# A change to a kernel

A Trainium2 kernel in raw Bass. Each change is traced through the code before it is run; then its result is given, and at the end why.

## The inputs

From the reference program:

~~~python
D_MODEL = 1024
BATCH = 1
SEQ = 2048
DEPTH = 1
ATT_HEADS = 8
ATT_KV_HEADS = 2
HEAD_DIM = 64
ATT_WIDTH = ATT_HEADS * HEAD_DIM
KV_WIDTH = ATT_KV_HEADS * HEAD_DIM
IDX_HEADS = 8
IDX_DIM = 64
TOPK_MAX = 256
Q_BLOCK = 128
ROPE_THETA = 500000.0
ROPE_FRACTION = 4
HG_HEADS = 4
HG_KDIM = 128
HG_VDIM = 128
HG_FWIDTH = HG_HEADS * HG_KDIM
HG_WIDTH = HG_HEADS * HG_VDIM
CHUNK = 64
MIX_WIDTH = ATT_WIDTH + HG_WIDTH
D_FF = ((-(-8 * D_MODEL // 3) + 255) // 256) * 256
NORM_EPS = 1e-6
IN_SPLITS = (ATT_WIDTH, KV_WIDTH, KV_WIDTH, IDX_HEADS * IDX_DIM, IDX_DIM, IDX_HEADS,
             HG_FWIDTH, HG_FWIDTH, HG_WIDTH, HG_WIDTH)
IN_WIDTH = sum(IN_SPLITS)
kernel_name = "hymba_dsa_hgrn2_sandwich_layer"
_drawn_inputs = setup_inputs
def setup_inputs(seed: int = 0) -> dict:
    key = jax.random.key(seed)
    ks = jax.random.split(key, 13)
    f32 = jnp.float32
    def w(k, shape, fan_in):
        return jax.random.normal(k, shape, f32) * (fan_in ** -0.5)
    def gain(k, shape):
        return 1.0 + 0.02 * jax.random.normal(k, shape, f32)
    return {
        "x": jax.random.normal(ks[0], (BATCH, SEQ, D_MODEL), f32),
        "norm_pre_mix": gain(ks[1], (DEPTH, D_MODEL)),
        "w_in": w(ks[2], (DEPTH, D_MODEL, IN_WIDTH), D_MODEL),
        "w_out": w(ks[3], (DEPTH, MIX_WIDTH, D_MODEL), MIX_WIDTH),
        "norm_post_mix": gain(ks[4], (DEPTH, D_MODEL)),
        "hg_lower_bound": jax.random.normal(ks[5], (DEPTH + 1, HG_FWIDTH), f32),
        "hg_out_norm": gain(ks[6], (DEPTH, HG_WIDTH)),
        "norm_pre_ffn": gain(ks[7], (DEPTH, D_MODEL)),
        "w_gate": w(ks[8], (DEPTH, D_MODEL, D_FF), D_MODEL),
        "w_up": w(ks[9], (DEPTH, D_MODEL, D_FF), D_MODEL),
        "w_down": w(ks[10], (DEPTH, D_FF, D_MODEL), D_FF),
        "norm_post_ffn": gain(ks[11], (DEPTH, D_MODEL)),
    }
def setup_inputs(seed=0):
    import zlib
    import numpy as np
    out = dict(_drawn_inputs(seed))
    spreads = {}
    factors = {'norm_post_mix': 3.496,
     'hg_out_norm': 3.459,
     'norm_pre_ffn': 3.443,
     'norm_post_ffn': 4.894}
    for name, (base, spread) in spreads.items():
        noise = np.random.default_rng([zlib.crc32(name.encode()), seed]).standard_normal(out[name].shape)
        drawn = base * np.exp(spread * noise) if base else spread * noise
        out[name] = __import__('jax').numpy.asarray(drawn.astype(out[name].dtype))
    for name, factor in factors.items():
        out[name] = (out[name] * factor).astype(out[name].dtype)
    return out
~~~

## The kernel

This version passes the check below. Parts that the changes do not touch are left out, as marked.

~~~python
from contextlib import ExitStack
import numpy as np
import concourse.bass as bass
from concourse import mybir
F32 = mybir.dt.float32
F32R = mybir.dt.float32r
BF16 = mybir.dt.bfloat16
ALU = mybir.AluOpType
ACT = mybir.ActivationFunctionType
AX_X = mybir.AxisListType.X
P = 128
T, D = 2048, 1024
NB = T // P
KD = D // P
HEADS, KV, HD = 8, 2, 64
# ... lines 16 to 20 left out
FF = 2816
NF = FF // P
# ... lines 23 to 27 left out
IN_W = sum(SPLITS)
# ... lines 29 to 31 left out
CW = 342
W_AT = [KD * sum(w for _, w in CHUNKS[:n]) for n in range(NC_IN)]
# ... lines 34 to 39 left out
SB = 512
NS = T // SB
TS = SB // P
def shape_constants():
# ... lines 44 to 48 left out
    for n, h in enumerate(LEVELS):
# ... lines 50 to 64 left out
        def sb(name, shape):
            return ctx.enter_context(nc.sbuf_tensor(name, shape, F32))
# ... lines 67 to 75 left out
def turned_rows(g, eng, link, kept, rt, b):
    eng.wait_ge(kept.row_in[b % 2], 16 * (b // 2 + 1))
    r = kept.row[:, b % 2, :]
    for c0, n_heads in ((Q0, HEADS + KV), (QI0, IH + 1)):
        x = r[:, c0:c0 + n_heads * HD].rearrange("p (h d) -> p h d", d=HD)
        x1, x2 = x[:, :, 0:ROPE], x[:, :, ROPE:2 * ROPE]
        cos = kept.rope[:, b, 0:1, :].broadcast_to([P, n_heads, ROPE])
        sin = kept.rope[:, b, 1:2, :].broadcast_to([P, n_heads, ROPE])
        for n, (xx, cs) in enumerate(((x1, cos), (x2, sin), (x2, cos), (x1, sin))):
# ... lines 85 to 88 left out
def project_hgrn_phase(nc, a, proj_d, mix_d, kept):
# ... lines 90 to 95 left out
    for n, (s, col) in enumerate(chunks):
# ... lines 97 to 104 left out
    for c in range(1, len(chunks)):
        if chunks[c][0] != chunks[c - 1][0]:
            for i, (load, norm) in enumerate(((-20, -11), (-18, -9), (-16, -7), (-4, -2))):
                e = len(tiles)
                tiles.append(4 * chunks[c][0] + i)
                turned_after[4 * c - 4 + i] = e
                normed_at[4 * c + norm] = e
                loaded_at.setdefault(4 * c + load, []).append(e)
                uses_tile[4 * c + i] = e
    NT = len(tiles)
    with ExitStack() as ctx:
        def sb(name, shape, dt=F32):
            return ctx.enter_context(nc.sbuf_tensor(name, shape, dt))
        def psum(name, shape):
            return ctx.enter_context(nc.psum_tensor(name, shape, F32))
        def sem(name):
            return ctx.enter_context(nc.semaphore("p_" + name))
        h_hi = sb("h_hi", [P, KD, 4 * P], F32R)
        h_lo = sb("h_lo", [P, KD, 4 * P], F32R)
        w_raw = sb("w_raw", [P, KD * CW])
        w_hi = sb("w_hi", [P, 2, KD * CW], F32R)
        w_lo = sb("w_lo", [P, 2, KD * CW], F32R)
        stage = sb("stage", [P, 2, 2, CW])
        xt = kept.xt
        gain = sb("gain_in", [P, D])
        ident = kept.ident
# ... lines 131 to 168 left out
        w_in = [sem("w_in0"), sem("w_in1")]
# ... lines 170 to 173 left out
        w_hi_ready, w_lo_ready = sem("w_hi_ready"), sem("w_lo_ready")
# ... lines 175 to 188 left out
        def enter(key, who):
            use[key] = len(reader)
            reader.append(who)
        def enter_turns(first, end):
            for n in range(first, end):
# ... lines 194 to 198 left out
        for b in range(NB):
            ends = [begin[b]] + [slot_end(b, k) for k in range(SLOTS)]
            for k, what in enumerate((("hqk", "tail"), ("decay0",), ("decay1",), ("level0",), ("decay2",),
# ... lines 202 to 233 left out
        def _(sp):
# ... lines 235 to 238 left out
            def load_w(c, u):
                if c >= 1:
                    sp.wait_ge(w_lo_ready, 2 * (c - 1) + u + 1)
                at, half = W_AT[chunks[c][1]], KD // 2 * width(c)
                sp.dma_start(w_raw[:, half_of(c, u)], a["w_in"][:, at + u * half:at + (u + 1) * half]).then_inc(w_in[u], 16)
            def store(n):
# ... lines 245 to 247 left out
                rows = proj_d[t * P:(t + 2) * P, c0:c0 + w].rearrange("(i p) e -> p i e", p=P)
                sp.dma_start(rows, stage[:, n // 2 % 2, :, 0:w]).then_inc(stored[n // 2 % 2], 16)
            def load_row(b):
# ... lines 251 to 254 left out
                sp.dma_start(row[:, b % 2, :], proj_d[b * P:(b + 1) * P, HQ0:IN_W]).then_inc(row_in[b % 2], 16)
# ... lines 256 to 272 left out
            for n in range(0, NPROD, 2):
                for e in loaded_at.get(n, []):
# ... lines 275 to 280 left out
                if n == 148:
                    wait_pair_full(sp, ("xT", NT - 1))
                    sp.dma_start(kept.causal[:], a["c_causal"]).then_inc(kept.const_in, 16)
                    sp.dma_start(kept.rope[:], a["c_rope"]).then_inc(kept.const_in, 16)
                    for b in range(2):
                        sp.dma_start(kept.row[:, b, 0:HQ0], proj_d[b * P:(b + 1) * P, 0:HQ0]).then_inc(kept.row_in[b], 16)
# ... lines 287 to 291 left out
        def _(pool):
# ... lines 293 to 300 left out
            def dense(first, end):
                for n in range(first, end):
# ... lines 303 to 321 left out
        def _(act):
# ... lines 323 to 334 left out
            def next_hi(c, u):
                act.wait_ge(w_in[u], 16 * (c + 1))
                e = half_of(c, u)
                s.activation(w_hi[:, c % 2, e], w_raw[:, e], ACT.Copy).then_inc(w_hi_ready, 1)
# ... lines 339 to 347 left out
            def dense(first, end):
                for n in range(first, end):
# ... lines 350 to 392 left out
            def store_mix(b):
                act.wait_ge(hg_half, b + 1)
                act.dma_start(mix_d[b * P:(b + 1) * P, ATT:D], mix[:]).then_inc(mix_stored, 16)
# ... lines 396 to 439 left out
        def _(dve):
# ... lines 441 to 451 left out
            def w_low(c, u):
                dve.wait_ge(w_hi_ready, 2 * c + u + 1)
                e = half_of(c, u)
                v.tensor_tensor(w_lo[:, c % 2, e], w_raw[:, e], w_hi[:, c % 2, e].bitcast(F32), ALU.subtract)\
                 .then_inc(w_lo_ready, 1)
            def dense(first, end):
                for n in range(first, end):
# ... lines 459 to 585 left out
            dve.wait_ge(kept.const_in, 2 * 16)
            scratch = decay[:].rearrange("p a m t -> p (a m t)")[:, 0:4 * (KV + HEADS) * ROPE]
            turned_rows(v, dve, link, kept, scratch.rearrange("p (n h d) -> p n h d", n=4, d=ROPE), 0)
# ... lines 589 to 591 left out
        def _(pe):
# ... lines 593 to 599 left out
            def product(n):
# ... lines 601 to 607 left out
                for k in range(KD):
                    if i == 0 and k % (KD // 2) == 0:
                        pe.wait_ge(w_lo_ready, 2 * c + k // (KD // 2) + 1)
                    at = k // (KD // 2) * KD // 2 * CW + k % (KD // 2) * w
                    e = slice(at, at + w)
                    t.matmul(out, h_hi[:, k, tok], w_hi[:, u, e], start=(k == 0), stop=False)
                    t.matmul(out, h_hi[:, k, tok], w_lo[:, u, e], start=False, stop=False)
                    last = t.matmul(out, h_lo[:, k, tok], w_hi[:, u, e], start=False, stop=(k == KD - 1))
                last.then_inc(tile_done, 1)
            def dense(first, end):
                for n in range(first, end):
# ... lines 619 to 682 left out
                levels(b, 0)
                carried(b, 0)
                dense(slot_end(b, 2), slot_end(b, 3))
                decays(b, 2)
                dense(slot_end(b, 3), slot_end(b, 4))
                levels(b, 1)
                carried(b, 1)
                dense(slot_end(b, 4), slot_end(b, 5))
                decays(b, 3)
                output(b, 0)
                dense(slot_end(b, 5), slot_end(b, 6))
                levels(b, 2)
                carried(b, 2)
                output(b, 1)
                dense(slot_end(b, 6), slot_end(b, 7))
                levels(b, 3)
                carried(b, 3)
                key_values(b)
                output(b, 2)
                dense(slot_end(b, 7), slot_end(b, 8))
            output(NB - 1, 3)
            dense(begin[NB], NPROD)
EARLY = tuple(range(1, NS)) + (0,)
LAST = NS - 1
# ... lines 707 to 714 stand in the diff
    FIRST_TWO = min(b for b in range(NB) if pairs_of(b) == 2)
    asked, answered = (1, 4, 7), (2, 5, 8)
    SEARCH = {(0, "A"): (0,), (0, "B"): (1,), (1, "A"): (2,), (2, "A"): (3,), (2, "B"): (4,), (3, "A"): (5,), (4, "A"): (6,),
              (4, "B"): (7,), (5, "A"): (8,), (6, "A"): (9,), (6, "B"): (10,), (7, "A"): (11,)}
    LATE_SEARCH = {(3, "B"): (0, 1), (4, "A"): (2,), (4, "B"): (3, 4), (5, "A"): (5,), (5, "B"): (6, 7),
                   (6, "A"): (8, 9), (6, "B"): (10,), (7, "A"): (11,)}
    def search(b, h, name):
        return (LATE_SEARCH if b and b % TS == 0 else SEARCH).get((h, name), ())
    def own_halvings(t):
        return (1, 0, 1, 0, 1, 1, 1, 0, 1) if NK(t) <= 2 * TOPK else (1, 1, 1, 0, 1, 1, 1, 1, 1)
    COUNTS = len(asked)
    items = []
    for s in EARLY:
        items += [("half", s, i) for i in range(TS)]
        items += [("part", s, 1, n, i) for n in range(2) for i in range(TS)]
    OUTS = [(n, i) for pair_of in range(0, TS, 2) for n in range(2) for i in (pair_of, pair_of + 1)]
    for s in range(NS):
        outs = [("out", s, 0, n, i) for n, i in OUTS]
        if s == 0:
            items += [("turn", 0, 0), ("turn", 0, 1)] + outs[:4]
            FIRST = len(items)
            items += [("turn", 0, 2), outs[4], ("turn", 0, 3)] + outs[5:]
        elif s < LAST:
            items += [outs[0], ("turn", s, 2), outs[1], ("turn", s, 3)] + outs[2:]
        else:
            items += [outs[0], ("turn", s, 2)] + outs[1:5] + [("turn", s, 3)] + outs[5:]
        first = [("up", s, 0, m, half, part) for part in range(2) for m in range(2) for half in range(2)]
        items += [("gap", s, 0), ("gap", s, 1)] + first[:3] + [("gap", s, 2), first[3], ("gap", s, 3)] + first[4:]
        made = 0
        for g, (f0, f1) in enumerate(GROUPS):
# ... lines 745 to 749 left out
            for n in range(2):
                for i in range(TS):
                    items.append(("down", s, g, n, i))
    at = {x: n for n, x in enumerate(items)}
# ... lines 754 to 758 left out
    for x in items:
        if x[0] in ("half", "turn", "gap"):
            h_order[x] = len(h_order)
        if x[0] != "gap":
            done_count[x] = len(done_count) + 1
            if bank_of(x) not in piece:
                piece[bank_of(x)] = len(pieces)
                pieces.append(bank_of(x))
    def added_later(s):
        return 0 < s < LAST
    def read_by(x):
        if x[0] == "part" or (x[0] == "out" and added_later(x[1])) or (x[0] == "down" and x[2] == 0):
            return "act"
        return "low" if x[0] in ("half", "turn") else "dve"
    read_count = {}
    for x in pieces:
        read_count[x] = 1 + (h_order[x] if read_by(x) == "low" else
                             sum(1 for y in pieces[:piece[x]] if read_by(y) == read_by(x)))
    units, unit_first, unit_last = [], [], []
    def units_of(x):
        if x[0] == "up":
            return [x[:5]]
        if x[0] == "part":
            return [("part", 0, x[2], x[3], j) for j in range(4)]
        if x[0] == "out":
            return [("out", x[1], x[2], x[3], j) for j in range(4)]
        f0, f1 = GROUPS[x[2]]
        return [("down", x[1], x[2], x[3], j) for j in range(f1 - f0)]
    unit_no = {}
    for n, x in enumerate(items):
        if x[0] in ("part", "out", "up", "down"):
            for u in units_of(x):
                if u not in unit_no:
                    unit_no[u] = len(units)
                    units.append(u)
# ... lines 794 to 799 stand in the diff
        loads_after.setdefault(freed, []).append(u)
# ... lines 801 to 809 stand in the diff
        weight[key] = w
    KEYS_1 = 2
    def openings(b, h):
        if b < 0:
            return [("keys", 0), ("q", 0)]
        if b == 0 and h == KEYS_1:
            return [("keys", 1)]
        if b + 1 < NB and h == HEADS - 1:
            return [("q", b + 1)]
        if b + 2 < NB and h == HEADS - 2:
            return [("qi", b + 2), ("keys", b + 2)]
        return []
    for b in range(NB):
        for c in range(pairs_of(b + 1) if 2 <= b + 1 < NB else 0):
            w = min(1024, NK(b + 1) - 1024 * c) / 1024
            for h in range(IH):
                slot(("i", b, c, h), 1.05 * w)
        slot(("s", b), 1.5)
        head = (23 * NK(b) / 1024 + 8) / HEADS
        for h in range(HEADS):
            shares = (0.4, 0.3, 0.3) if pairs_of(b) == 2 else (0.5, 0.5)
            if h == HEADS - 2 and b + 2 < NB:
                slot(("O", b, 0), 1.0)
            for name, share in zip("ABC", shares):
                slot((name, b, h), head * share)
# ... lines 835 to 837 left out
    for s in range(-1, NS - 1):
# ... lines 839 to 841 left out
        last = at["out", s + 1, 0, 0, 0] - 1
# ... lines 843 to 846 left out
        beside = sum(BESIDE.get(x, 0) for x in mine)
        each = (sum(weight[k] for k in window) - beside) / sum(x not in BESIDE for x in mine)
        so_far, spent = 0.0, 0.0
        for k in window:
            so_far += weight[k]
            first = done
            while done <= last and spent + BESIDE.get(items[done][0], each) <= so_far + 1e-6:
                spent += BESIDE.get(items[done][0], each)
                done += 1
            fills[k] = (first, done)
        assert done == last + 1
    with ExitStack() as ctx:
        def sb(name, shape, dt=F32):
            return ctx.enter_context(nc.sbuf_tensor(name, shape, dt))
        def sb_two(name, shape, raw_name, raw_shape):
            at = -(-nc.sbuf_base // 32) * 32
            rounded = sb(name, shape, F32R)
            return rounded, nc.alloc_sbuf_tensor_at(raw_name, raw_shape, F32, offset=at)
        def psum(name, shape):
            return ctx.enter_context(nc.psum_tensor(name, shape, F32))
        def sem(name):
            return ctx.enter_context(nc.semaphore("m_" + name))
        ident, causal, row = kept.ident, kept.causal, kept.row
        wis = sb("wis", [P, 2, IH])
        KT, acc_last = sb_two("KT", [P, 3, T], "acc_last", [P, 6, D])
# ... lines 872 to 877 left out
        mid = sb("mid", [P, 1])
        cnt = sb("cnt", [P, 1])
        side = sb("side", [P, 2], mybir.dt.uint8)
        sign = sb("sign", [P, 2])
        goal = sb("goal", [P, 2])
        act_cnt = sb("act_cnt", [P, 1])
        act_sign = sb("act_sign", [P, 2])
        act_goal = sb("act_goal", [P, 2])
        left = sb("left", [P, 1])
        left_all = sb("left_all", [P, 1])
        left_int = sb("left_int", [P, 1], mybir.dt.int32)
        iota8 = sb("iota8", [P, 8])
        top8 = sb("top8", [P, 8])
        want8 = sb("want8", [P, 8])
        use8 = sb("use8", [P, 8], mybir.dt.uint8)
        prob = sb("prob", [P, 2, T])
        mnp = sb("mnp", [P, HEADS, 2])
        nmx = sb("nmx", [P, HEADS])
        den = sb("den", [P, HEADS])
        rden = sb("rden", [P, HEADS])
        pT = sb("pT", [P, 2, 512])
        rel = prob[:, 0, :].rearrange("p (n k) -> p n k", n=2)
        h_at = -(-nc.sbuf_base // 32) * 32
        h_hi = sb("h2_hi", [P, KD, SB], F32R)
# ... lines 902 to 909 stand in the diff
        gain = sb("gain", [P, D])
        ss = sb("ss_d", [P, 12])
        var = sb("var_d", [P, 12])
        rstd = sb("rstd_d", [P, 12])
        mhalf = sb("mhalf_d", [P, 1])
        SA = psum("SA", [P, 2, 1024])
        SC = psum("SC", [P, 512])
        PJ = psum("PJ_d", [P, 3, 512])
        row_in = kept.row_in
        pool_step, dve_step = sem("pool_step"), sem("dve_step")
        iota_ready = sem("iota_ready")
        rows_ready, value0_ready = sem("rows_ready"), sem("value0_ready")
        hi_out = sem("hi_out")
        doubled = {"q": sem("q_doubled"), "qi": sem("qi_doubled")}
        sa_full = sem("sa_full")
        sa_free_act, sa_free_dve, pt_ready = sem("sa_free_act"), sem("sa_free_dve"), sem("pt_ready")
        rel_read = sem("rel_read")
        bias_ready = sem("bias_ready")
        mid_ready, counted = sem("mid_ready"), sem("counted")
        left_ready, left_max = sem("left_ready"), sem("left_max")
        nmx_ready, prob_ready = sem("nmx_ready"), sem("prob_ready")
        pv_done = sem("pv_done")
        att_half = sem("att_half")
        stored = sem("stored")
# ... lines 934 to 939 stand in the diff
        part_in = [sem(f"part_in{n}") for n in range(TS)]
        share_added = sem("share_added")
        x_in = [sem(f"x_in{n}") for n in range(TS)]
        back_in = [sem(f"back_in{n}") for n in range(TS)]
        g_ffn_in, g_mix_in, g_out_in = sem("g_ffn_in"), sem("g_mix_in"), sem("g_out_in")
        tanh_ready, hid_hi_ready, hid_lo_ready = sem("tanh_ready"), sem("hid_hi_ready"), sem("hid_lo_ready")
        ss_ready, rstd_ready = sem("ss_ready"), sem("rstd_ready")
        x1_ready, xn_ready = sem("x1_ready"), sem("xn_ready")
        h_hi_ready, h_lo_ready = sem("h_hi_ready"), sem("h_lo_ready")
        out_ready = sem("out_ready")
        x1_stored = [sem(f"x1_stored{n}") for n in range(TS)]
        out_stored = [sem(f"out_stored{n}") for n in range(TS)]
        use, reader, pt_order, idx_order, hi_order = {}, [], {}, {}, {}
        def enter(key, who):
            use[key] = len(reader)
            reader.append(who)
        def enter_openings(b, h):
            for key in openings(b, h):
                hi_order[key] = len(hi_order)
                enter(key, "dve")
                if key[0] == "qi":
                    enter_slot(("O", b, 0))
        def enter_scores(b, h):
            for p in range(pairs_of(b)):
                enter(("att", b, h, p), "dve")
        def enter_items(first, end):
            for x in items[first:end]:
                if x[0] == "gap":
                    enter(x, "h")
        def enter_slot(key):
            enter_items(*fills.get(key, (0, 0)))
# ... lines 971 to 995 left out
        for key in use:
            who = reader[use[key]]
            if who == "pt":
                _, b, h, p = key
                pair_read.append((pt_ready, pt_order[b, h, min(2 * p + 1, NCH(b) - 1)] + 1))
            elif who == "h":
                pair_read.append((h_lo_ready, h_order[key] + 1))
            else:
                counts[who] += 1
                pair_read.append((sa_free_act if who == "act" else sa_free_dve, counts[who]))
# ... lines 1006 to 1041 left out
        HALF_AT = {s: n % 2 * (KD // 2) for n, s in enumerate(EARLY)}
# ... lines 1043 to 1046 left out
        root_user = [({"mix": x1_ready, "x1": xn_ready, "ff": out_ready}[what], i) for what, i in root_order]
        def share_of(i):
            return (share_a, share_b)[i // 2][:, i % 2, :]
        def wait_summed(eng, s, i):
            if added_later(s):
                eng.wait_ge(share_added, TS * (s - 1) + i + 1)
            else:
                wait_piece_read(eng, ("out", s, 0, 1, i))
        def root_no(s, what, i):
            return 12 * s + root_order.index((what, i))
        def mix_slot(b):
            return (pt_order[b + 1, 0, 0] + 1) % 2 if b + 1 < NB else 0
        block = ctx.enter_context(nc.Block())
        @block.sync
        def _(sp):
            def load_att(b):
                if b >= 2:
                    wait_pair_full(sp, ("q", b - 2))
                if b == 2:
                    sp.wait_ge(value0_ready, 1)
                sp.dma_start(row[:, b % 2, 0:HQ0], proj_d[b * P:(b + 1) * P, 0:HQ0]).then_inc(row_in[b % 2], 16)
            def store(b):
                sp.wait_ge(att_half, b + 1)
                sp.dma_start(mix_d[b * P:(b + 1) * P, 0:ATT], pT[:, mix_slot(b), :]).then_inc(stored, 16)
            def load_unit(u):
# ... lines 1072 to 1077 stand in the diff
                    c0 = m * D + half * SB
                    sp.dma_start(to, a["w_gu"][f, :, c0:c0 + SB]).then_inc(w_in[u % RING], 16)
                else:
                    g, n, j = units[u][2:]
# ... lines 1082 to 1087 stand in the diff
                to = tile[:, 0:TS, HALF_AT[s] * P:HALF_AT[s] * P + D - ATT]
                rows = mix_d[TS * s * P:TS * (s + 1) * P, ATT:D].rearrange("(i p) e -> p i e", p=P)
                sp.dma_start(to, rows).then_inc(half_in[s], 16)
            def store_part(s, i):
                t = TS * s + i
                wait_piece_read(sp, ("part", s, 1, 1, i))
                sp.dma_start(x1_d[t * P:(t + 1) * P, :], acc[:, i, :]).then_inc(part_stored[i], 16)
            def load_part(s, i):
                t = TS * s + i
                if s == LAST:
                    wait_pair_full(sp, ("att", NB - 1, HEADS - 1, pairs_of(NB - 1) - 1))
                    to = acc_last[:, i, :]
                else:
                    wait_piece(sp, ("up", s - 1, NF - 1, 1, 1))
                    to = share_of(i)
                sp.wait_ge(part_stored[i], 16 * s)
                sp.dma_start(to, x1_d[t * P:(t + 1) * P, :]).then_inc(part_in[i], 16)
            def load_mix(s, i):
                t = TS * s + i
                sp.wait_ge(stored, 16 * (t + 1))
                if s == 0:
                    wait_piece(sp, ("half", EARLY[-1], TS - 1))
                sp.dma_start(tile[:, mix_home(i), 0:ATT], mix_d[t * P:(t + 1) * P, 0:ATT]).then_inc(mix_in[i % 2], 16)
            def load_x(s, i):
                t = TS * s + i
                sp.dma_start(tile[:, X_HOME[i], :], a["x"][0, t * P:(t + 1) * P, :]).then_inc(x_in[i], 16)
            def load_back(s, i):
                t = TS * s + i
                sp.wait_ge(x1_stored[i], 16 * (s + 1))
                sp.dma_start(tile[:, BACK_HOME[i], :], x1_d[t * P:(t + 1) * P, :]).then_inc(back_in[i], 16)
            def store_x1(s, i):
                t = TS * s + i
                sp.wait_ge(x1_ready, t + 1)
                sp.dma_start(x1_d[t * P:(t + 1) * P, :], acc_of(s)[:, i, :]).then_inc(x1_stored[i], 16)
# ... lines 1122 to 1129 left out
            def after(n):
                x = items[n]
                s = x[1]
                if n >= 2 and items[n - 2][0] == "part" and items[n - 2][1] > 0 and items[n - 2][3] == 1:
                    store_part(*items[n - 2][1::3])
                if x == ("part", s, 1, 0, 0) and EARLY.index(s) + 2 < NS:
# ... lines 1136 to 1139 left out
                if x == ("part", EARLY[-1], 1, 1, 0):
# ... lines 1141 to 1153 left out
                if x[0] == "out" and s and x[3:] in OUTS[:TS]:
                    i = OUTS.index(x[3:])
                    if i == TS - 1:
                        sp.wait_ge(out_ready, TS * s)
                        load_gain("norm_post_mix", g_mix_in)
                        load_gain_ffn()
                    store_out(s - 1, i)
                    if i == 0:
                        load_back(s - 1, 3)
                    elif i < 3:
                        load_x(s, i + 1)
                if x[0] == "gap":
                    store_x1(s, x[2])
                    if x[2] == TS - 1:
                        load_gain("norm_post_ffn", g_out_in)
                if x == ("down", s, NG - 2, 1, TS - 1):
                    wait_piece(sp, x)
                    if s + 1 < NS:
                        load_mix(s + 1, 0)
                        load_mix(s + 1, 1)
                    load_back(s, 0)
                if x == ("down", s, NG - 1, 1, TS - 1):
                    wait_piece(sp, x)
                    load_back(s, 1)
# ... lines 1178 to 1183 stand in the diff
            for u in range(RING):
                if u == 2:
                    load_halves(EARLY[0])
                if u == 4:
                    load_halves(EARLY[1])
                load_unit(u)
            for b in range(NB):
                if b + 2 < NB:
                    load_att(b + 2)
                if b >= 1:
                    store(b - 1)
                if b == TS:
                    wait_piece(sp, ("turn", 0, 1))
                    load_mix(0, 3)
                for c in range(pairs_of(b + 1) if 2 <= b + 1 < NB else 0):
                    for h in range(IH):
                        fill(("i", b, c, h))
                fill(("s", b))
                for h in range(HEADS):
                    if h == HEADS - 2:
                        fill(("O", b, 0))
                    for name in "ABC"[0:1 + pairs_of(b)]:
                        fill((name, b, h))
            store(NB - 1)
            load_mix(NS - 1, 3)
            for n in range(*TAIL):
                after(n)
            store_out(NS - 1, 0)
            load_back(NS - 1, 3)
# ... lines 1213 to 1218 stand in the diff
        @block.gpsimd
        def _(pool):
            g = nc.gpsimd
            link = linker(pool, pool_step)
            def prep(b):
                turned_rows(g, pool, link, kept, kept.rt, b)
                r = row[:, b % 2, :]
                if b >= 4:
                    pool.wait_ge(rel_read, idx_order[b - 2, pairs_of(b - 2) - 1, IH - 1] + 1)
                g.tensor_copy(V[:, b, :], r[:, V0:V0 + KV * HD])
                g.tensor_scalar(wis[:, b % 2, :], r[:, WI0:WI0 + IH], IDX_SCALE, None, ALU.mult)\
                    .then_inc(rows_ready, 1)
            g.tensor_copy(V[:, 0, :], row[:, 0, V0:V0 + KV * HD]).then_inc(value0_ready, 1)
            prep(1)
            link(g.memset(mhalf[:], -0.5))
            g.iota(iota8[:], [[1, 8]], base=0, channel_multiplier=0,
                   allow_small_or_imprecise_dtypes=True).then_inc(iota_ready, 1)
            def root(n):
                c = slice(n % 12, n % 12 + 1)
                pool.wait_ge(ss_ready, n + 1)
                if n >= 12:
                    used, i = root_user[n % 12]
                    pool.wait_ge(used, TS * (n // 12 - 1) + i + 1)
                link(g.tensor_scalar(var[:, c], ss[:, c], EPS, None, ALU.add))
# ... lines 1243 to 1248 left out
            def fill(key):
                for n in range(*fills.get(key, (0, 0))):
# ... lines 1251 to 1270 left out
        def _(act):
# ... lines 1272 to 1320 left out
            def split_unit(u):
                act.wait_ge(w_in[u % RING], 16 * (u // RING + 1))
                s_.activation(w_hi[:, u % RING, :], w_raw[:, u % RING, :], ACT.Copy).then_inc(w_hi_ready, 1)
# ... lines 1324 to 1335 left out
            def evict(x):
# ... lines 1337 to 1340 left out
                if half == 0 and x[0] == "part" and EARLY.index(s) >= 1:
# ... lines 1342 to 1345 left out
                to = acc[:, i, :] if x[0] == "part" else acc_of(s)[:, i, :]
                s_.activation(to[:, half * 512:(half + 1) * 512], PJ[:, piece[x] % 3, :], ACT.Copy).then_inc(pj_act, 1)
            def tanh(x):
# ... lines 1349 to 1352 left out
                wait(act, hid_lo_ready, NF * s + f - 1)
                s_.activation(act_up[:, f % 2, :], PJ[:, piece[bank_of(x)] % 3, :], ACT.Tanh, scale=0.5).then_inc(tanh_ready, 1)
            def step(n):
                x, y = item_at(n), item_at(n - 1)
                if y[0] in ("part", "out", "down") and read_by(y) == "act":
# ... lines 1358 to 1380 left out
                for u in splits_at.get(n, []):
                    split_unit(u)
            def fill(key):
                for n in range(*fills.get(key, (0, 0))):
# ... lines 1385 to 1414 left out
        def _(dve):
# ... lines 1416 to 1468 left out
            def topk_part(t, part):
# ... lines 1470 to 1473 left out
                if t < 2:
                    if part == 0:
# ... lines 1476 to 1479 left out
                if part == 0:
# ... lines 1481 to 1485 left out
                elif part < 10:
                    if part in answered:
                        answer(t, answered.index(part) + 1)
                    for _ in range(own_halvings(t)[part - 1]):
                        halve(t)
                    if part in asked:
                        ask(t)
                elif part == 10:
                    if part in answered:
# ... lines 1495 to 1511 left out
                            for _ in take8(t):
                                dve.drain()
                    v.tensor_scalar(bias[:, t % 2, 0:NK(t)], score[:, 0:NK(t)], 2.0 / 3 * TAKEN, -NEG, ALU.is_gt,
                                    ALU.mult).then_inc(bias_ready, 1)
            def scores(b, h):
                back = HEADS * b + h - 2
                if back >= 0:
                    bb, hh = divmod(back, HEADS)
                    wait_pair_full(dve, ("pT", bb, hh, pairs_of(bb) - 1))
                dve.wait_ge(bias_ready, b + 1)
                for p in range(pairs_of(b)):
                    key = ("att", b, h, p)
                    w = min(1024, NK(b) - 1024 * p)
                    cols = slice(1024 * p, 1024 * p + w)
                    wait_pair_full(dve, key)
                    least = mnp[:, h, p:p + 1] if pairs_of(b) == 2 else nmx[:, h:h + 1]
                    v.tensor_tensor_reduce(prob[:, h % 2, cols], pair(key)[:, 0:w], bias[:, b % 2, cols], 1.0,
                                           -TAKEN, ALU.add, ALU.min, least).then_inc(sa_free_dve, 1)
                if pairs_of(b) == 2:
                    wait_pair_read(dve, use[key])
                    v.tensor_tensor(nmx[:, h:h + 1], mnp[:, h, 0:1], mnp[:, h, 1:2], ALU.min).then_inc(nmx_ready, 1)
            def attention_half(b):
                dve.wait_ge(pv_done, pt_order[b, HEADS - 1, NCH(b) - 1] + 1)
                link(v.reciprocal(rden[:], den[:]))
                v.tensor_tensor(pT[:, mix_slot(b), :].rearrange("p (h d) -> p h d", d=HD),
# ... lines 1537 to 1543 stand in the diff
                tok = slice(x[2] * P, (x[2] + 1) * P)
                v.tensor_tensor(h_lo[:, k0:k1, tok], heads(turned_at(x), k1 - k0),
                                h_hi[:, k0:k1, tok].bitcast(F32), ALU.subtract)\
                 .then_inc(h_lo_ready, 1)
            def gate(x):
                s, f = x[1:3]
                au = act_up[:, f % 2, :]
                dve.wait_ge(tanh_ready, NF * s + f + 1)
                v.scalar_tensor_tensor(au, au, 1.0, PJ[:, piece[bank_of(x)] % 3, :], ALU.add, ALU.mult).then_inc(pj_dve, 1)
            def hidden(x):
                s, f = x[1:3]
                au = act_up[:, f % 2, :]
                wait_piece(dve, x)
                wait_piece_read(dve, ("up", s, f, 0))
                v.tensor_tensor(au, au, PJ[:, piece[bank_of(x)] % 3, :], ALU.mult).then_inc(pj_dve, 1)
                if f >= HID:
                    wait_piece(dve, ("down", s, (f - HID) // 4, 1, TS - 1))
                wait_piece_read(dve, ("up", s, f, 1))
                v.tensor_scalar(hid[:, f % HID, 0, :], au, 0.5, None, ALU.mult).then_inc(hid_hi_ready, 1)
                dve.wait_ge(hid_hi_ready, NF * s + f + 1)
                v.scalar_tensor_tensor(hid[:, f % HID, 1, :], au, 0.5, hid[:, f % HID, 0, :].bitcast(F32),
                                       ALU.mult, ALU.subtract).then_inc(hid_lo_ready, 1)
            def add_piece(x):
                kind, s, g, half, i = x
                wait_piece(dve, x)
                if kind == "out" and s == LAST:
                    dve.wait_ge(part_in[i], 16 * s)
                elif kind == "out":
                    wait_piece_read(dve, ("part", s, 1, half, i))
                else:
                    wait_piece_read(dve, (kind, s, g - 1, half, i))
# ... lines 1575 to 1605 left out
            def step(n):
# ... lines 1607 to 1625 left out
                for u in splits_at.get(n - 1, []):
# ... lines 1627 to 1629 left out
            def fill(key):
                for n in range(*fills.get(key, (0, 0))):
# ... lines 1632 to 1664 left out
        def _(pe):
            t = nc.tensor
            taken = []
            def take(key):
                assert use[key] == len(taken), key
                taken.append(key)
                wait_pair_free(pe, key)
            def open_split(key):
# ... lines 1673 to 1675 left out
                first = ((K0, K0 + HD, KI0) if what == "keys" else
                         [(Q0 if what == "q" else QI0) + h * HD for h in range(HEADS)])
                take(key)
                for h, c0 in enumerate(first):
# ... lines 1680 to 1718 left out
                    for kb in range(4 * c, min(4 * c + 4, b + 1)):
                        last = t.matmul(SC[:, h * HD:(h + 1) * HD], pT[:, m % 2, (kb % 4) * P:(kb % 4 + 1) * P],
                                        V[:, kb, g * HD:(g + 1) * HD], start=(kb == 0), stop=(kb == b))
                    last.then_inc(pv_done, 1)
            def turn(x, rows):
                if x[0] == "gap":
                    take(x)
                elif piece[x] >= 3:
                    wait_piece_read(pe, pieces[piece[x] - 3])
                for k in range(KD if x[0] == "gap" else KD // 2):
                    last = t.transpose(turned_at(x)[:, k * P:(k + 1) * P], rows[:, k * P:(k + 1) * P], ident[:])
                last.then_inc(sa_full if x[0] == "gap" else piece_done, 1)
            def item(n):
                x = items[n]
                s = x[1]
                if x[0] == "half":
                    pe.wait_ge(half_in[s], 16)
                    turn(x, tile[:, x[2], HALF_AT[s] * P:])
                if x[0] == "turn":
                    pe.wait_ge(mix_in[x[2] % 2], 16 * (2 * s + x[2] // 2 + 1))
                    turn(x, tile[:, mix_home(x[2]), :])
                if x[0] == "gap":
                    pe.wait_ge(xn_ready, TS * s + x[2] + 1)
                    turn(x, tile[:, X_HOME[x[2]], :])
# ... lines 1743 to 1750 stand in the diff
                to = PJ[:, bank % 3, :]
                if x[0] == "up":
                    f, m, second = x[2:5]
                    part = x[5] if f == 0 else None
                    tok = slice(0, SB) if part is None else slice(part * SB // 2, (part + 1) * SB // 2)
                    if f == 0 and m == 0 and second == 0:
                        wait_pair_read(pe, use["gap", s, 2 * part + 1])
                    r = unit_no[x[:5]] % RING
                    for c in range(4 * second, 4 * second + 4):
                        w = slice((c % 4) * P, (c % 4 + 1) * P)
                        t.matmul(to[:, tok], w_hi[:, r, w], h_hi[:, c, tok], start=(c == 0 and part != 1), stop=False)
                        t.matmul(to[:, tok], w_hi[:, r, w], h_lo[:, c, tok], start=False, stop=False)
                        last = t.matmul(to[:, tok], w_lo[:, r, w], h_hi[:, c, tok], start=False,
                                        stop=(c == KD - 1 and part != 0))
                    last.then_inc(piece_done, 1)
                    return
                g, half, i = x[2:]
                tok = slice(i * P, (i + 1) * P)
                if x[0] == "part" and half == 0:
                    wait_piece_read(pe, ("half", s, i))
                if x[0] in ("part", "out"):
                    if x[0] == "out" and g == 0 and half == 0:
                        wait_piece_read(pe, ("turn", s, i))
                    parts = range(4 * g, 4 * g + 4)
                else:
                    parts = range(*GROUPS[g])
                for k in parts:
                    if x[0] == "down" and half == 0 and i == 0:
                        pe.wait_ge(hid_lo_ready, NF * s + k + 1)
                    r = unit_no[x[0], 0 if x[0] == "part" else s, g, half, k - parts[0]] % RING
                    if x[0] == "down":
                        hi, lo = hid[:, k % HID, 0, tok], hid[:, k % HID, 1, tok]
                    else:
                        at_k = HALF_AT[s] + k - parts[0] if x[0] == "part" else k
                        hi, lo = h_hi[:, at_k, tok], h_lo[:, at_k, tok]
                    t.matmul(to, hi, w_hi[:, r, :], start=(k == parts[0]), stop=False)
                    t.matmul(to, hi, w_lo[:, r, :], start=False, stop=False)
                    last = t.matmul(to, lo, w_hi[:, r, :], start=False, stop=(k == parts[-1]))
                last.then_inc(piece_done, 1)
            def fill(key):
                for n in range(*fills.get(key, (0, 0))):
# ... lines 1792 to 1805 left out
                fill(("s", b))
                for h in range(HEADS):
                    if h + 1 < HEADS:
                        scores(b, h + 1)
                    for key in openings(b, h):
                        open_split(key)
                        if key[0] == "qi":
                            fill(("O", b, 0))
                    fill(("A", b, h))
                    for p in range(pairs_of(b)):
                        turn_probs(b, h, p)
                        fill(("BC"[p], b, h))
                        values(b, h, p)
            for n in range(*TAIL):
                item(n)
def layout_in(w_in):
    w = w_in.reshape(KD, P, IN_W).transpose(1, 0, 2)
    return np.concatenate([w[:, :, c:c + n].reshape(P, KD * n) for c, n in CHUNKS], 1)
def layout_gu(w_gate, w_up):
    w = np.stack([w_gate, w_up]).reshape(2, KD, P, NF, P)
    return np.ascontiguousarray(w.transpose(3, 2, 0, 1, 4)).reshape(NF, P, 2 * KD * P)
def build(nc, a, out):
    proj_d = nc.dram_tensor("proj_d", [T, IN_W], F32, kind="Internal").ap()
    mix_d = nc.dram_tensor("mix_d", [T, D], F32, kind="Internal").ap()
    ctx = ExitStack()
# ... lines 1831 to 1837 stand in the diff
def kernel(**inputs):
    import concourse.bacc as bacc
    from concourse.bass_utils import run_bass_kernel_spmd
    given = {n: np.ascontiguousarray(inputs[n]) for n in inputs}
    arrays = {n: given[n] for n in ("x", "norm_pre_mix", "norm_post_mix", "hg_lower_bound", "hg_out_norm",
                                    "norm_pre_ffn", "norm_post_ffn")}
    arrays["w_in"] = layout_in(given["w_in"][0])
    arrays["w_out"] = given["w_out"][0]
    arrays["w_gu"] = layout_gu(given["w_gate"][0], given["w_up"][0])
    arrays["w_down"] = given["w_down"][0]
    arrays.update(shape_constants())
    nc = bacc.Bacc("TRN2", target_bir_lowering=False, num_devices=1)
    a = {n: nc.dram_tensor(f"in_{n}", v.shape, mybir.dt.from_np(v.dtype), kind="ExternalInput").ap()
         for n, v in arrays.items()}
    out = nc.dram_tensor("out_y", (1, T, D), F32, kind="ExternalOutput").ap()
    build(nc, a, out)
    r = run_bass_kernel_spmd(nc, [{f"in_{n}": v for n, v in arrays.items()}], core_ids=[0])
    return r.results[0]["out_y"]
~~~

## The check

Each version is built for the chip and then run in the instruction-level simulator with its race detector on. The run must end, and the outputs must be finite and agree with the reference within bounds. A version can fail by a data race, a semaphore race, a deadlock, NaN or inf, wrong values, a read of memory that it has not written, or a refusal by the build. The simulator fills memory that was never written with NaN and refuses most reads of bytes that still belong to an earlier tile.

## Change 1, to the kernel above

~~~diff
--- before.py
+++ after.py
@@ -707,8 +707,10 @@
 GROUPS = [(f, min(f + 4, NF)) for f in range(0, NF, 4)]
 NG = len(GROUPS)
 HID = 5
+NU = 2 * 4 + 4 * NF + 2 * NF
 RING = 8
-def mixer_phase(nc, a, proj_d, mix_d, x1_d, out, kept):
+SPLIT_KEPT = (1, 2, 3)
+def mixer_phase(nc, a, proj_d, mix_d, x1_d, split_d, out, kept):
     NK = lambda b: (b + 1) * P
     NCH = lambda b: -(-NK(b) // 512)
     pairs_of = lambda b: -(-NK(b) // 1024)
@@ -794,6 +796,18 @@
                     unit_first.append(n)
                     unit_last.append(n)
                 unit_last[unit_no[u]] = n
+    kept_at, home, split_no, stored_no, users = {}, {}, {}, {}, [0] * RING
+    for u, unit in enumerate(units):
+        same = (unit[0],) + unit[2:]
+        if unit[0] != "part" and unit[1] == 0:
+            kept_at[same] = len(kept_at)
+            home[unit] = u
+            users[u % RING] += 1
+            stored_no[u] = users[u % RING]
+        if unit[0] == "part" or unit[1] not in SPLIT_KEPT:
+            split_no[u] = len(split_no)
+    def keeper(u):
+        return home[(units[u][0], 0) + units[u][2:]]
     loads_after, split_step = {}, dict(enumerate((0, 0, 1, 1, 3, 4, 5, 6)))
     for u in range(RING, len(units)):
         freed = unit_last[u - RING]
@@ -801,9 +815,12 @@
         again = u > RING and unit_last[u - 1 - RING] == freed
         split_step[u] = min(max(freed + 2, split_step.get(u - 1, 0) + again), unit_first[u] - 3)
         assert split_step[u] > freed and split_step[u] >= split_step.get(u - 1, 0)
-    splits_at = {}
+    splits_at, stores_after = {}, {}
     for u, n in split_step.items():
-        splits_at.setdefault(n, []).append(u)
+        if u in split_no:
+            splits_at.setdefault(n, []).append(u)
+        if u in stored_no:
+            stores_after.setdefault(n + 2, []).append(u)
     slots, weight = [], {}
     def slot(key, w):
         slots.append(key)
@@ -902,8 +919,8 @@
         h_lo = sb("h2_lo", [P, KD, SB], F32R)
         share_a = nc.alloc_sbuf_tensor_at("share_a", [P, 2, D], F32, offset=h_at + 4 * KD // 2 * SB)
         share_b = nc.alloc_sbuf_tensor_at("share_b", [P, 2, D], F32, offset=h_at + 4 * KD * SB + 4 * KD // 2 * SB)
-        w_hi = sb("wd_hi", [P, RING, SB], F32R)
-        w_lo, w_raw = sb_two("wd_lo", [P, RING, SB], "wd_raw", [P, RING, SB])
+        w_two, w_land = sb_two("wd", [P, RING, 2, SB], "wd_land", [P, RING, 2, SB])
+        w_hi, w_lo, w_raw = w_two[:, :, 0, :], w_two[:, :, 1, :], w_land[:, :, 1, :]
         hid, tile = sb_two("hid", [P, HID, 2, SB], "tile", [P, HID, D])
         act_up = sb("act_up", [P, 2, SB])
         acc = sb("acc", [P, TS, D])
@@ -934,6 +951,7 @@
         piece_done, pj_act, pj_dve = sem("piece_done"), sem("pj_act"), sem("pj_dve")
         w_in = [sem(f"w_in{n}") for n in range(RING)]
         w_hi_ready, w_lo_ready = sem("w_hi_ready"), sem("w_lo_ready")
+        split_stored = [sem(f"split_stored{n}") for n in range(RING)]
         mix_in = [sem("mix_in0"), sem("mix_in1")]
         half_in = {s: sem(f"half_in{s}") for s in EARLY}
         part_stored = [sem(f"part_stored{n}") for n in range(TS)]
@@ -1072,6 +1090,14 @@
                 kind = units[u][0]
                 if u >= RING:
                     wait_piece(sp, items[unit_last[u - RING]])
+                if u - RING in stored_no:
+                    sp.wait_ge(split_stored[u % RING], 16 * stored_no[u - RING])
+                if u not in split_no:
+                    first = keeper(u)
+                    sp.wait_ge(split_stored[first % RING], 16 * stored_no[first])
+                    at = kept_at[(kind,) + units[u][2:]]
+                    sp.dma_start(w_land[:, u % RING], split_d[at]).then_inc(w_in[u % RING], 16)
+                    return
                 to = w_raw[:, u % RING, :]
                 if kind == "up":
                     f, m, half = units[u][2:]
@@ -1082,6 +1108,10 @@
                     k = 4 * g + j
                     src = a["w_down" if kind == "down" else "w_out"]
                     sp.dma_start(to, src[k * P:(k + 1) * P, n * SB:(n + 1) * SB]).then_inc(w_in[u % RING], 16)
+            def store_split(u):
+                sp.wait_ge(w_lo_ready, split_no[u] + 1)
+                at = kept_at[(units[u][0],) + units[u][2:]]
+                sp.dma_start(split_d[at], w_land[:, u % RING]).then_inc(split_stored[u % RING], 16)
             def load_halves(s):
                 if EARLY.index(s) >= 2:
                     wait_piece(sp, ("half", EARLY[EARLY.index(s) - 2], TS - 1))
@@ -1178,6 +1208,8 @@
                     load_back(s, 2)
                 for u in loads_after.get(n, []):
                     load_unit(u)
+                for u in stores_after.get(n, []):
+                    store_split(u)
             def fill(key):
                 for n in range(*fills.get(key, (0, 0))):
                     after(n)
@@ -1213,6 +1245,8 @@
             for i in range(1, TS):
                 store_out(NS - 1, i)
             sp.wait_ge(stored, 16 * NB)
+            for r in range(RING):
+                sp.wait_ge(split_stored[r], 16 * users[r])
             for i in range(TS):
                 sp.wait_ge(x1_stored[i], 16 * NS)
                 sp.wait_ge(out_stored[i], 16 * NS)
@@ -1537,7 +1571,7 @@
                                 SC[:].rearrange("p (h d) -> p h d", d=HD),
                                 rden[:].unsqueeze(2).broadcast_to([P, HEADS, HD]), ALU.mult).then_inc(att_half, 1)
             def split_unit(u):
-                dve.wait_ge(w_hi_ready, u + 1)
+                dve.wait_ge(w_hi_ready, split_no[u] + 1)
                 v.tensor_tensor(w_lo[:, u % RING, :], w_raw[:, u % RING, :], w_hi[:, u % RING, :].bitcast(F32), ALU.subtract).then_inc(w_lo_ready, 1)
             def turned_low(x, k0, k1):
                 dve.wait_ge(h_hi_ready, h_order[x] + 1)
@@ -1743,8 +1777,11 @@
                 if x[0] in ("half", "turn", "gap"):
                     return
                 for u in units_of(x):
-                    if unit_first[unit_no[u]] == n:
-                        pe.wait_ge(w_lo_ready, unit_no[u] + 1)
+                    v = unit_no[u]
+                    if unit_first[v] == n and v in split_no:
+                        pe.wait_ge(w_lo_ready, split_no[v] + 1)
+                    elif unit_first[v] == n:
+                        pe.wait_ge(w_in[v % RING], 16 * (v // RING + 1))
                 bank = piece[bank_of(x)]
                 if bank >= 3 and not (x[0] == "up" and 1 in x[4:]):
                     wait_piece_read(pe, pieces[bank - 3])
@@ -1831,7 +1868,8 @@
     kept = Carried(nc, ctx)
     project_hgrn_phase(nc, a, proj_d, mix_d, kept)
     x1_d = nc.dram_tensor("x1_d", [T, D], F32, kind="Internal").ap()
-    mixer_phase(nc, a, proj_d, mix_d, x1_d, out, kept)
+    split_d = nc.dram_tensor("split_d", [NU, P, 2, SB], F32, kind="Internal").ap()
+    mixer_phase(nc, a, proj_d, mix_d, x1_d, split_d, out, kept)
     ctx.close()
 _INS = ["x", "norm_pre_mix", "w_in", "w_out", "norm_post_mix", "hg_lower_bound", "hg_out_norm",
         "norm_pre_ffn", "w_gu", "w_down", "norm_post_ffn"]
~~~

### Trace

1. The hunks in order.
- Constants: `NU = 2 * 4 + 4 * NF + 2 * NF`, `SPLIT_KEPT = (1, 2, 3)`, and a `split_d` argument.
- Unit tables: `kept_at`, `home`, `split_no`, `stored_no`, `users`, and `keeper`.
- `splits_at` is filtered, and `stores_after` is added at step `n + 2`.
- SBUF: `wd_hi`, `wd_lo` and `wd_raw` become `wd` and `wd_land`, both `[P, RING, 2, SB]`, with views `w_hi`, `w_lo`, `w_raw`.
- Eight semaphores `split_stored`.
- `load_unit` gains a wait for the store and a direct load from `split_d`; `store_split` is new.
- `after` issues stores behind its loads; the SP tail gains eight waits.
- The DVE `split_unit` and the PE weight wait change their counts; `build` makes `split_d`.

2. Table sizes. `NF` is 2816/128 = 22, so `NU` = 8 + 88 + 44 = 140. Units 0..7 are the eight `part` units. Slab s = 0 adds 8 `out`, 88 `up` and 44 `down` units, which are units 8..147. Dropping the slab index leaves 140 distinct keys, so `kept_at` runs 0..139 and fits. Slabs 1, 2 and 3 take 148..567. `split_no` covers exactly 0..147 because all three slabs are in `SPLIT_KEPT`; for those units `split_no[u]` equals u. `keeper(148)` is unit 8, and `keeper(567)` is unit 147. No index misses.

3. Layout. The old pair took 2 × 8 × 512 × 4 bytes = 32 KiB per partition; `wd` takes 8 × 2 × 512 × 4 = 32 KiB. There is no growth, and `h_at` is computed earlier. `w_raw` is half 1 of `w_land`, the same bytes as `w_lo`, as before. `w_hi` is half 0. A direct load `w_land[:, u % RING]` has shape [128, 2, 512], and `split_d[at]` is [128, 2, 512], both F32, so the DMA does not cast on the SP queue. The matmuls later read those bytes under `w_two`; the stored bytes are the rounded `w_hi` and `w_lo` themselves, so the values return unchanged.

4. Does a store read finished halves? ACT writes `w_hi` and raises `w_hi_ready`; DVE waits `split_no[u] + 1`, writes `w_lo` and raises `w_lo_ready`. SP waits `w_lo_ready` at `split_no[u] + 1`. For u = 8 the count is 9: eight part splits and this one. For u = 147 it is 148. The skipped units make no increments, so the numbering stays dense. The chain also covers `w_hi`, since the DVE increment follows its wait on ACT. The suspicion of a half-written store closes here.

5. Can SP block on a store it has not issued? `load_unit(u + RING)` comes at step `unit_last[u]` and waits `split_stored` for u. In `after`, loads stand ahead of stores, so the store must lie at a strictly earlier step. The store step is `split_step[u] + 2`, and `split_step[u]` is at most `unit_first[u] - 3`, hence the store is at `unit_first[u] - 1` or earlier, below `unit_last[u]`. With L the last part item, outs begin at L + 3. Units 8..11 split at L - 2, L - 1, L, L and store at L, L + 1, L + 2, L + 2. Units 12..15 have `freed` = L and first use L + 5; they split at L + 2 and store at L + 4. Unit 8 is last used no earlier than L + 3. The order holds.

6. Can `store_split` wedge SP against DVE? DVE splits through `splits_at.get(n - 1, [])`, that is at its step `split_step + 1`, one before the SP store step. For DVE to get there, PE may need items up to `split_step + 1`. A unit first used by such an item has its own split step at least two earlier, and its load earlier still, so SP has already issued it. SP loads already wait on `wait_piece` for their own item, so SP follows the PE in any case. Inside attention slots, the rows and stores SP issues for block b stand ahead of the fills of that block. The order inside DVE's and ACT's `step` is partly left out; the printed lines show no cycle.

7. Slot reuse. For a stored unit, the next load waits both `wait_piece(sp, items[unit_last[u - RING]])` and `split_stored`; thus PE's reads and the DMA's read of both halves precede the overwrite. The direct load now also overwrites `w_hi`, whose writer ACT is ordered through DVE and PE to that piece. From u = 156 on, the predecessor is a direct unit with no store, and the piece wait alone covers its readers. ACT overwriting `w_hi` for unit 16 comes after `w_in`, whose load waited for unit 8's store.

8. DRAM. A direct load waits `split_stored[first % RING]` at `16 * stored_no[first]`. Unit 8 is slot 0's first user, count 16; unit 144 is slot 0's 18th, count 288. Could two stores share a slot's semaphore in flight? Store u + 8 needs load u + 8, and that load waited for store u in full. The Trainium skill (DMA: Bandwidth & Descriptors) states that only the full increment of 16 means all data has landed, and that two in-flight DMAs sharing a semaphore can fool a wait; here they never overlap. Every `split_d` row is therefore written before it is read.

9. The PE waits. Split units use `w_lo_ready` at `split_no[v] + 1`. Direct units wait `w_in[v % RING]` at `16 * (v // RING + 1)`. For v = 148 that is slot 4, count 16 × 19 = 304; units 4, 12, ..., 148 in slot 4 are 19 loads, so the count agrees. For v = 567, slot 7, it is 16 × 71 = 1136. The next load in the slot starts only after the PE piece, so no later increments fill an earlier wait. The wait sits at `unit_first[v] == n`, before the first matmul, and later items on the same unit follow in PE order.

10. Names. In `load_unit`, `at` and `first` are local and no printed line there uses the outer ones. In the PE `item`, `v` is local, and the PE block names its engine `t`. In the tail, `users[r]` is 17 or 18 per slot, matching 140 stores. Lowered shapes of matmul operands are unchanged: 128 or 512 contiguous elements of one slot half.

11. Weighing. Counts, order and slot reuse all agree. The riskiest new access is the direct load over both halves of a slot that a store may still be reading; `sp.wait_ge(split_stored[u % RING], 16 * stored_no[u - RING])` closes it, with the store shown to be issued earlier on SP. The residual risk is a cycle through the unseen part of `step`. The forecast is that the version passes.

Verdict before the run: it passes the check (chance of passing: 88 in 100).

### Result

The version read memory that it had not written, or went out of bounds.

~~~text
RuntimeError: Attempt to read data for sbuf tensor wd_land_9566 (id: 85) accessed memory that's potentially conflicting with
  - wd (line 877, 
~~~

## Trying a fix

The cut message refuses a read through wd_land of bytes that belong to wd. Line 877 is the return of sb, where wd is allocated; the accessing line is cut off. ACT writes half 0 of a slot through w_hi and DVE half 1 through w_lo, both views of wd. The change's store_split then reads both halves as w_land[:, u % RING], first for unit 8: its w_lo_ready wait orders the bytes but does not change their owner. The split's own reads of w_raw are sound, since a load has just written them under wd_land. The mirror slip is the direct load: it writes wd_land, while PE reads wd. A repair must give both transfers the name wd, as F32 so that SP's DMA does not cast; renaming only the store would leave the load.

~~~diff
--- before.py
+++ after.py
@@ -1097,5 +1097,5 @@
                     sp.wait_ge(split_stored[first % RING], 16 * stored_no[first])
                     at = kept_at[(kind,) + units[u][2:]]
-                    sp.dma_start(w_land[:, u % RING], split_d[at]).then_inc(w_in[u % RING], 16)
+                    sp.dma_start(w_two[:, u % RING].bitcast(F32), split_d[at]).then_inc(w_in[u % RING], 16)
                     return
                 to = w_raw[:, u % RING, :]
@@ -1112,5 +1112,5 @@
                 sp.wait_ge(w_lo_ready, split_no[u] + 1)
                 at = kept_at[(units[u][0],) + units[u][2:]]
-                sp.dma_start(split_d[at], w_land[:, u % RING]).then_inc(split_stored[u % RING], 16)
+                sp.dma_start(split_d[at], w_two[:, u % RING].bitcast(F32)).then_inc(split_stored[u % RING], 16)
             def load_halves(s):
                 if EARLY.index(s) >= 2:
~~~

After the patch the store reads bytes under the name that ACT and DVE wrote, and a direct load writes under the name that PE reads. Raw landings keep wd_land and are read as w_raw before a split replaces them. Shapes, addresses, counts and waits are unchanged. The main new risk is the build: an F32 DMA now writes a tensor that F32R matmuls read, with no engine rounding it. A synchronization fault hidden by the early stop is the smaller risk. Chance of passing: 62 in 100.

The patched version passed the check.

The run confirms that both transfers under `wd`, as F32, pass the check; the F32 write to an F32R tensor was not refused. Neither hunk was tested alone, so the need for the load's rename rests on the code. Addresses, waits and data are the same as before, so the patch only quiets the check. It gives up no overlap and no part of the change; the patched version was not run on a chip.

## Why change 1 failed

The deciding rule follows from the check's text and the cut message: for most reads, bytes must be read under the tensor that last wrote them, and semaphore order does not change that. Before the change, loads and the split's reads used the raw tensor, and PE read the rounded ones that the split had written. The bitcast matters on the load because the Trainium skill (DMA: Bandwidth & Descriptors) says a float32r destination always casts, and a cast needs GpSimd.

The trace in hindsight. Step 3 went wrong. It set the two names side by side ("The matmuls later read those bytes under `w_two`") and closed on "the stored bytes are the rounded `w_hi` and `w_lo` themselves, so the values return unchanged". It took equal addresses to make the names interchangeable.

Step 4 asked only whether the halves were finished, not under which tensor they were written. Step 8's "Every `split_d` row is therefore written before it is read" covered the DRAM side only.

The printed lines sufficed: `w_hi, w_lo, w_raw = w_two[:, :, 0, :], w_two[:, :, 1, :], w_land[:, :, 1, :]` shows which tensor each writer uses, and the stated check refuses most reads of bytes that belong to another tile.

Step 11's "riskiest new access" was the slot overwrite, which its quoted wait does order.

To carry over. When a change adds an access to SBUF bytes that two tensor names share, list for each range of those bytes the name of its last writer and the name of each reader: this simulator refuses most reads under the other name, however well semaphores order them.
